# Attention phase: new order and pacing of the filler work, some stores moved to the ScalarE DMA queue, fewer and wider Q/K loads, delayed output stores

A Trainium2 kernel in Tile, reviewed for correctness before it was run.

## The reference

~~~python
import math
import jax, jax.numpy as jnp
from jax import lax
import numpy as np
D_MODEL = 1024
BATCH = 1
SEQ = 1024
DEPTH = 1
MEM_LEN = 256
MAX_POS_OFFSET = 1024
ML_HEADS = 4
ML_DQK = 128
ML_DV = 256
ML_CHUNK = 64
ML_CONV = 4
DA_HEADS = 8
DA_DHEAD = 64
DA_DV = 2 * DA_DHEAD
Q_BLOCK = 128
ROPE_THETA = 10000.0
XA_HEADS = 4
XA_DHEAD = D_MODEL // XA_HEADS
FFN_HIDDEN = -(-8 * D_MODEL // (3 * 256)) * 256
ALPHA = (2.0 * DEPTH) ** 0.25
BETA = (8.0 * DEPTH) ** -0.25
LN_EPS = 1e-5
ML_QK_W = 2 * ML_HEADS * ML_DQK
ML_V_W = ML_HEADS * ML_DV
ML_O_W = ML_HEADS * ML_DV
ML_IF_W = 2 * ML_HEADS
DA_Q_W = DA_HEADS * 2 * DA_DHEAD
DA_K_W = DA_HEADS * 2 * DA_DHEAD
DA_V_W = DA_HEADS * DA_DV
GATE_W = 2 * D_MODEL
IN_SIZES = (ML_QK_W, ML_V_W, ML_O_W, ML_IF_W, DA_Q_W, DA_K_W, DA_V_W, GATE_W)
IN_DIM = ML_QK_W + ML_V_W + ML_O_W + ML_IF_W + DA_Q_W + DA_K_W + DA_V_W + GATE_W
F_GATE_OFFSET = ML_QK_W + ML_V_W + ML_O_W + ML_HEADS
kernel_name = 'hybrid_mlstm_diffattn_gated_deepnorm'
def layer_norm(x, g, b):
    xf = x.astype(jnp.float32)
    mu = xf.mean(-1, keepdims=True)
    var = jnp.square(xf - mu).mean(-1, keepdims=True)
    return ((xf - mu) * lax.rsqrt(var + LN_EPS) * g + b).astype(x.dtype)
def head_layer_norm(h, g):
    mu = h.mean(-1, keepdims=True)
    var = jnp.square(h - mu).mean(-1, keepdims=True)
    return (h - mu) * lax.rsqrt(var + LN_EPS) * g
def head_rms_norm(h, g):
    hf = h.astype(jnp.float32)
    return hf * lax.rsqrt(jnp.square(hf).mean(-1, keepdims=True) + LN_EPS) * g
def causal_dwconv(x, w, b):
    K, C = w.shape
    y = lax.conv_general_dilated(x, w[:, None, :], window_strides=(1,), padding=((K - 1, 0),),
                                 dimension_numbers=('NWC', 'WIO', 'NWC'), feature_group_count=C)
    return y + b
def rope(x, pos):
    half = x.shape[-1] // 2
    inv = ROPE_THETA ** (-jnp.arange(half, dtype=jnp.float32) / half)
    ang = pos.astype(jnp.float32)[..., None] * inv
    cos = jnp.cos(ang)[:, :, None, :]
    sin = jnp.sin(ang)[:, :, None, :]
    x1, x2 = x[..., :half], x[..., half:]
    return jnp.concatenate([x1 * cos - x2 * sin, x2 * cos + x1 * sin], axis=-1).astype(x.dtype)
def mlstm_chunkwise(q, k, v, i_pre, f_pre):
    B, S, H, dk = q.shape
    dv = v.shape[-1]
    L = ML_CHUNK
    nc = S // L
    f32 = jnp.float32
    def chunks(t):
        return t.astype(f32).reshape(B, nc, L, H, t.shape[-1]).transpose(1, 0, 3, 2, 4)
    def gchunks(t):
        return t.astype(f32).reshape(B, nc, L, H).transpose(1, 0, 3, 2)
    qc = chunks(q) * (dk ** -0.5)
    kc, vc = chunks(k), chunks(v)
    ic = gchunks(i_pre)
    lfc = jax.nn.log_sigmoid(gchunks(f_pre))
    causal = jnp.tril(jnp.ones((L, L), dtype=bool))
    def step(carry, inp):
        C, n, m = carry
        qb, kb, vb, ib, lfb = inp
        bcum = jnp.cumsum(lfb, axis=-1)
        dmat = bcum[..., :, None] - bcum[..., None, :] + ib[..., None, :]
        dmat = jnp.where(causal, dmat, -jnp.inf)
        inter = bcum + m[..., None]
        m_row = jnp.maximum(inter, dmat.max(-1))
        w_inter = jnp.exp(inter - m_row)
        w_intra = jnp.exp(dmat - m_row[..., None])
        qk = jnp.einsum('bhtd,bhsd->bhts', qb, kb) * w_intra
        num = (w_inter[..., None] * jnp.einsum('bhtd,bhdv->bhtv', qb, C)
               + jnp.einsum('bhts,bhsv->bhtv', qk, vb))
        den = w_inter * jnp.einsum('bhtd,bhd->bht', qb, n) + qk.sum(-1)
        h = num / jnp.maximum(jnp.abs(den), jnp.exp(-m_row))[..., None]
        b_last = bcum[..., -1]
        g = b_last[..., None] - bcum + ib
        m_new = jnp.maximum(b_last + m, g.max(-1))
        decay = jnp.exp(b_last + m - m_new)
        ws = jnp.exp(g - m_new[..., None])
        C_new = decay[..., None, None] * C + jnp.einsum('bhs,bhsd,bhsv->bhdv', ws, kb, vb)
        n_new = decay[..., None] * n + jnp.einsum('bhs,bhsd->bhd', ws, kb)
        return (C_new, n_new, m_new), h
    init = (jnp.zeros((B, H, dk, dv), f32), jnp.zeros((B, H, dk), f32), jnp.zeros((B, H), f32))
    _, hs = lax.scan(step, init, (qc, kc, vc, ic, lfc))
    return hs.transpose(1, 0, 3, 2, 4).reshape(B, S, H, dv)
def diff_attention(q, k, v, lam):
    B, S, H, _, d = q.shape
    dv = v.shape[-1]
    nb = S // Q_BLOCK
    qb = q.reshape(B, nb, Q_BLOCK, H, 2, d).transpose(1, 0, 3, 4, 2, 5)
    kt = k.transpose(0, 2, 3, 1, 4)
    vt = v.transpose(0, 2, 1, 3)
    kpos = jnp.arange(S)
    scale = d ** -0.5
    def block(args):
        qi, i = args
        s = jnp.einsum('bhcqd,bhckd->bhcqk', qi, kt).astype(jnp.float32) * scale
        qpos = i * Q_BLOCK + jnp.arange(Q_BLOCK)
        s = jnp.where(kpos[None, :] <= qpos[:, None], s, -jnp.inf)
        p = jax.nn.softmax(s, axis=-1)
        a = p[:, :, 0] - lam * p[:, :, 1]
        return jnp.einsum('bhqk,bhkv->bhqv', a.astype(vt.dtype), vt)
    o = lax.map(block, (qb, jnp.arange(nb)))
    return o.transpose(1, 0, 3, 2, 4).reshape(B, S, H, dv)
def setup_inputs(seed: int = 0) -> dict:
    key = jax.random.key(seed)
    ks = jax.random.split(key, 32)
    def nrm(i, shape, scale):
        return jax.random.normal(ks[i], shape, jnp.float32) * scale
    D, F = D_MODEL, FFN_HIDDEN
    x = nrm(0, (BATCH, SEQ, D), 1.0)
    mem = nrm(1, (BATCH, MEM_LEN, D), 1.0)
    offs = jax.random.randint(ks[2], (BATCH, 1), 0, MAX_POS_OFFSET, dtype=jnp.int32)
    positions = offs + jnp.arange(SEQ, dtype=jnp.int32)[None, :]
    w_in = nrm(3, (DEPTH, D, IN_DIM), D ** -0.5)
    b_in = nrm(4, (DEPTH, IN_DIM), 0.02)
    b_in = b_in.at[:, F_GATE_OFFSET:F_GATE_OFFSET + ML_HEADS].add(jnp.linspace(3.0, 6.0, ML_HEADS))
    conv_w = nrm(5, (DEPTH, ML_CONV, ML_QK_W), ML_CONV ** -0.5)
    conv_b = nrm(6, (DEPTH, ML_QK_W), 0.02)
    ml_norm_w = 1.0 + nrm(7, (DEPTH, ML_HEADS * ML_DV), 0.02)
    lam_q1 = nrm(8, (DEPTH, DA_DHEAD), 0.1)
    lam_k1 = nrm(9, (DEPTH, DA_DHEAD), 0.1)
    lam_q2 = nrm(10, (DEPTH, DA_DHEAD), 0.1)
    lam_k2 = nrm(11, (DEPTH, DA_DHEAD), 0.1)
    da_norm_w = 1.0 + nrm(12, (DEPTH, DA_HEADS * DA_DV), 0.02)
    w_proj_a = nrm(13, (DEPTH, ML_V_W, D), ML_V_W ** -0.5)
    w_proj_b = nrm(14, (DEPTH, DA_V_W, D), DA_V_W ** -0.5)
    w_mix_out = nrm(15, (DEPTH, D, D), BETA * D ** -0.5)
    ln1_g = 1.0 + nrm(16, (DEPTH, D), 0.02)
    ln1_b = nrm(17, (DEPTH, D), 0.02)
    w_xq = nrm(18, (DEPTH, D, XA_HEADS * XA_DHEAD), D ** -0.5)
    w_xk = nrm(19, (DEPTH, D, XA_HEADS * XA_DHEAD), D ** -0.5)
    w_xv = nrm(20, (DEPTH, D, XA_HEADS * XA_DHEAD), D ** -0.5)
    w_xo = nrm(21, (DEPTH, XA_HEADS * XA_DHEAD, D), BETA * (XA_HEADS * XA_DHEAD) ** -0.5)
    ln2_g = 1.0 + nrm(22, (DEPTH, D), 0.02)
    ln2_b = nrm(23, (DEPTH, D), 0.02)
    w_ffn_gate = nrm(24, (DEPTH, D, F), D ** -0.5)
    w_ffn_up = nrm(25, (DEPTH, D, F), D ** -0.5)
    w_ffn_down = nrm(26, (DEPTH, F, D), BETA * F ** -0.5)
    ln3_g = 1.0 + nrm(27, (DEPTH, D), 0.02)
    ln3_b = nrm(28, (DEPTH, D), 0.02)
    return {'x': x, 'mem': mem, 'positions': positions, 'w_in': w_in, 'b_in': b_in,
            'conv_w': conv_w, 'conv_b': conv_b, 'ml_norm_w': ml_norm_w,
            'lam_q1': lam_q1, 'lam_k1': lam_k1, 'lam_q2': lam_q2, 'lam_k2': lam_k2,
            'da_norm_w': da_norm_w, 'w_proj_a': w_proj_a, 'w_proj_b': w_proj_b,
            'w_mix_out': w_mix_out, 'ln1_g': ln1_g, 'ln1_b': ln1_b,
            'w_xq': w_xq, 'w_xk': w_xk, 'w_xv': w_xv, 'w_xo': w_xo, 'ln2_g': ln2_g, 'ln2_b': ln2_b,
            'w_ffn_gate': w_ffn_gate, 'w_ffn_up': w_ffn_up, 'w_ffn_down': w_ffn_down,
            'ln3_g': ln3_g, 'ln3_b': ln3_b}
def reference(x, mem, positions, w_in, b_in, conv_w, conv_b, ml_norm_w, lam_q1, lam_k1, lam_q2,
              lam_k2, da_norm_w, w_proj_a, w_proj_b, w_mix_out, ln1_g, ln1_b, w_xq, w_xk, w_xv,
              w_xo, ln2_g, ln2_b, w_ffn_gate, w_ffn_up, w_ffn_down, ln3_g, ln3_b):
    B, S, D = x.shape
    M = mem.shape[1]
    offsets = [int(o) for o in np.cumsum(IN_SIZES)[:-1]]
    for l in range(DEPTH):
        proj = jnp.einsum('bsd,de->bse', x, w_in[l]) + b_in[l]
        ml_qk, ml_v, ml_o, ml_if, da_q, da_k, da_v, gates = jnp.split(proj, offsets, axis=-1)
        qk = jax.nn.silu(causal_dwconv(ml_qk, conv_w[l], conv_b[l]))
        mq, mk = jnp.split(qk, 2, axis=-1)
        h = mlstm_chunkwise(mq.reshape(B, S, ML_HEADS, ML_DQK), mk.reshape(B, S, ML_HEADS, ML_DQK),
                            ml_v.reshape(B, S, ML_HEADS, ML_DV),
                            ml_if[..., :ML_HEADS], ml_if[..., ML_HEADS:])
        h = head_layer_norm(h, ml_norm_w[l].reshape(ML_HEADS, ML_DV)).reshape(B, S, ML_V_W)
        y_a = (jax.nn.sigmoid(ml_o) * h).astype(x.dtype) @ w_proj_a[l]
        dq = rope(da_q.reshape(B, S, DA_HEADS * 2, DA_DHEAD), positions).reshape(B, S, DA_HEADS, 2, DA_DHEAD)
        dk = rope(da_k.reshape(B, S, DA_HEADS * 2, DA_DHEAD), positions).reshape(B, S, DA_HEADS, 2, DA_DHEAD)
        dvv = da_v.reshape(B, S, DA_HEADS, DA_DV)
        lam_init = 0.8 - 0.6 * math.exp(-0.3 * l)
        lam = (jnp.exp(jnp.sum(lam_q1[l] * lam_k1[l]).astype(jnp.float32))
               - jnp.exp(jnp.sum(lam_q2[l] * lam_k2[l]).astype(jnp.float32)) + lam_init)
        o = diff_attention(dq, dk, dvv, lam)
        o = head_rms_norm(o, da_norm_w[l].reshape(DA_HEADS, DA_DV)) * (1.0 - lam_init)
        y_b = o.reshape(B, S, DA_V_W).astype(x.dtype) @ w_proj_b[l]
        g_a, g_b = jnp.split(jax.nn.sigmoid(gates), 2, axis=-1)
        mix = (g_a * y_a + g_b * y_b) @ w_mix_out[l]
        x = layer_norm(ALPHA * x + mix, ln1_g[l], ln1_b[l])
        xq = (x @ w_xq[l]).reshape(B, S, XA_HEADS, XA_DHEAD)
        xk = (mem @ w_xk[l]).reshape(B, M, XA_HEADS, XA_DHEAD)
        xv = (mem @ w_xv[l]).reshape(B, M, XA_HEADS, XA_DHEAD)
        s = jnp.einsum('bqhd,bkhd->bhqk', xq, xk).astype(jnp.float32) * (XA_DHEAD ** -0.5)
        p = jax.nn.softmax(s, axis=-1)
        xo = jnp.einsum('bhqk,bkhd->bqhd', p.astype(xv.dtype), xv).reshape(B, S, XA_HEADS * XA_DHEAD)
        x = layer_norm(ALPHA * x + xo @ w_xo[l], ln2_g[l], ln2_b[l])
        hid = jax.nn.silu(x @ w_ffn_gate[l]) * (x @ w_ffn_up[l])
        x = layer_norm(ALPHA * x + hid @ w_ffn_down[l], ln3_g[l], ln3_b[l])
    return x
_first_inputs = setup_inputs
def setup_inputs(seed=0):
    import zlib
    import numpy as np
    out = dict(_first_inputs(seed))
    spreads = {}
    factors = {'conv_b': 8.0,
     'ml_norm_w': 8.0,
     'lam_k1': 8.0,
     'lam_q2': 8.0,
     'da_norm_w': 8.0,
     'ln1_g': 2.742,
     'ln1_b': 2.761,
     'ln2_g': 2.712,
     'ln2_b': 2.798,
     'ln3_g': 3.117,
     'ln3_b': 2.74}
    for name, (base, spread) in spreads.items():
        noise = np.random.default_rng([zlib.crc32(name.encode()), seed]).standard_normal(out[name].shape)
        drawn = base * np.exp(spread * noise) if base else spread * noise
        out[name] = __import__('jax').numpy.asarray(drawn.astype(out[name].dtype))
    for name, factor in factors.items():
        out[name] = (out[name] * factor).astype(out[name].dtype)
    return out
_narrow_inputs = setup_inputs
def setup_inputs(seed=0):
    out = dict(_narrow_inputs(seed))
    wider = {'ml_norm_w': 5.23, 'da_norm_w': 3.61, 'ln3_g': 3.51, 'ln3_b': 3.51}
    for name, times in wider.items():
        mean = out[name].mean()
        out[name] = (mean + times * (out[name] - mean)).astype(out[name].dtype)
    return out
_drawn_inputs = setup_inputs
def setup_inputs(seed=0):
    import zlib
    import numpy as np
    out = dict(_drawn_inputs(seed))
    spreads = {}
    factors = {}
    for name, (base, spread) in spreads.items():
        noise = np.random.default_rng([zlib.crc32(name.encode()), seed]).standard_normal(out[name].shape)
        drawn = base * np.exp(spread * noise) if base else spread * noise
        out[name] = __import__('jax').numpy.asarray(drawn.astype(out[name].dtype))
    for name, factor in factors.items():
        out[name] = (out[name] * factor).astype(out[name].dtype)
    return out
~~~

## The kernel before

This version passed the check below.

Parts that the change does not touch are left out, as marked.

~~~python
import heapq
import math
from collections import deque
from contextlib import ExitStack
import numpy as np
import concourse.bass as bass
import concourse.tile as tile
from concourse import mybir
from concourse._compat import with_exitstack
F = mybir.dt.float32
R = mybir.dt.float32r
I32 = mybir.dt.int32
AF = mybir.ActivationFunctionType
OP = mybir.AluOpType
AX = mybir.AxisListType
PSUM = bass.MemoryType.PSUM
DRAM = bass.MemoryType.DRAM
T = 1024
D = 1024
KT = 8
FT = 22
NQ = FT // 2
PLAN_L = (("s", "v"), None)
ALPHA = 2.0 ** 0.25
LAM_INIT = 0.8 - 0.6 * math.exp(-0.3 * 0)
EPS = 1e-5
BIG = 1e30
NEG = -1e30
AHEAD = 200
X_AT = (3, 4, 6, 7, 9, 10, 12, 13)
NROPE = 4
NRAW = 4
AHEAD_T = 80
NG_A = 5
FILL_0 = ("P0", "V0", "G0")
FILL = (("P1", "P2", "q0", "G0"), ("V2", "P3", "q1", "G0"), ("P4", "q2", "G0", "G0"), ("V4", "P5", "q3", "G0"),
        ("P6", "v0", "G0", "G0", "G0"), ("V6", "P7", "v1", "G0"), ("v2", "v3", "G0", "h0", "h1", "h2", "h3", "Y0"), ("Y4",))
QUANTA = {"P": 32, "V": 32, "G": 16, "q": 8, "v": 8, "h": 0, "Y": 64}
PUMPS = 60
PUMP_S = 1
PUMP_T = 2
PUMP_O = 2
LAG_O = 5
LAG_LN = 24
NT = 6
CUT = 640
LAG_B = (25, 25)
LAG_B0 = 30
AHEAD_U = 150
LN2_POOL = (0, 1)
HALVES = (slice(0, 512), slice(512, 1024))
LAG_SM = 14
AHEAD_S = 100
class Weave:
# ... lines 55 to 61 left out
    def add(self, name, gen):
        self.queue.append((name, gen))
    def later(self, quanta, fn):
        heapq.heappush(self.due, (self.t + quanta, self.n, fn))
        self.n += 1
# ... lines 67 to 90 left out
    def flush(self):
        while self.due:
            heapq.heappop(self.due)[2]()
def bcast(ap, n):
    return bass.AP(tensor=ap.tensor, offset=ap.offset, ap=[[0, 128], [1, n]])
@with_exitstack
def hybrid_layer(ctx: ExitStack, tc: tile.TileContext, a: dict, out: bass.AP):
    nc = tc.nc
    V, S, G, PE = nc.vector, nc.scalar, nc.gpsimd, nc.tensor
    dma = nc.sync.dma_start
    cst = ctx.enter_context(tc.tile_pool(name="cst", bufs=1))
    wp = ctx.enter_context(tc.tile_pool(name="wp", bufs=3))
    xp = ctx.enter_context(tc.tile_pool(name="xp", bufs=4))
    ps = ctx.enter_context(tc.tile_pool(name="ps", bufs=4, space=PSUM))
    dr = ctx.enter_context(tc.tile_pool(name="dr", bufs=1, space=DRAM))
    ctx.enter_context(tc.manual_schedule(engines={mybir.EngineType.PE}))
    W = Weave()
    turn = {"h": 0, "l": 0, "plan": None}
    hi_plan = ["s", "g"]
    lo_plan = ["v", "v", "v", "g"]
    def to_hi(dst, src, eng=None):
        if eng is None:
            eng = hi_plan[turn["h"] % len(hi_plan)]
            turn["h"] += 1
        if eng == "s":
            S.activation(dst, src, AF.Copy)
        elif eng == "g":
            G.tensor_scalar(dst, src, 1.0, 0.0, op0=OP.mult, op1=OP.add)
        else:
            V.tensor_copy(dst, src)
    def to_lo(dst, src, hi, eng=None):
        if eng is None:
            eng = lo_plan[turn["l"] % len(lo_plan)]
            turn["l"] += 1
        (V if eng == "v" else G).tensor_tensor(dst, src, hi.bitcast(F), op=OP.subtract)
    def mm(o, l, r, start=False, stop=False):
        PE.matmul(o, l, r, start=start, stop=stop, skip_group_check=True)
# ... lines 128 to 131 left out
    def load_w(src, pool=None):
        with tc.high_priority(offset=AHEAD):
            raw = (pool or wp).tile([128, 1024], F, tag="wraw", name="wraw", bufs=NRAW if pool else 3)
            n = int(np.prod(src.shape[1:]))
            dst = raw[:, :n]
            if len(src.shape) == 3:
                dst = dst.rearrange("p (k c) -> p k c", k=src.shape[1])
            dma(dst, src)
        return raw
    def split_w(src, pool=None):
        n = src.shape[-1]
        eh, el = turn["plan"] or (None, None)
        hi = (pool or wp).tile([128, 512], R, tag="whi", name="whi", bufs=6 if pool else 4)
        lo = (pool or wp).tile([128, 512], R, tag="wlo", name="wlo", bufs=6 if pool else 4)
        with tc.high_priority(offset=AHEAD):
            to_hi(hi[:, :n], src, eh)
            to_lo(lo[:, :n], src, hi[:, :n], el)
        return hi, lo
    def split_all(src, n=1024, pool=None):
        return [split_w(src[:, s:min(s + 512, n)], pool) for s in range(0, n, 512)]
    def cut(pair, c0, c1):
        return pair[0][:, c0:c1], pair[1][:, c0:c1]
    def acc_tile(name="acc"):
        return ps.tile([128, 512], F, tag="acc", name=name, bufs=3)
    def sm_tile(name="sm"):
        return ps.tile([128, 512], F, tag="sm", name=name, bufs=5)
# ... lines 158 to 167 left out
    def g_tm(wsrc, nk, units, evac):
        w = []
        for g0 in range(0, nk, 4):
            gn = min(4, nk - g0)
            w += split_all(load_w(wsrc[:, g0:g0 + gn, :]), gn * 256)
        for u, ((ah, al), c0) in enumerate(units):
            acc = acc_tile()
            for k in range(nk):
                wk = cut(w[k // 2], (k % 2) * 256, (k % 2) * 256 + 256)
                for i in range(2):
                    c = slice(c0 + i * 128, c0 + i * 128 + 128)
                    mm3(acc[:, i * 256:(i + 1) * 256], (ah[:, k, c], al[:, k, c]), wk,
                        k == 0 and i == 0, k == nk - 1)
                yield
            evac(u, acc)
    def big4(pool, tag, bufs):
        return [(pool.tile([128, 8, 512], R, tag=tag, name="bh", bufs=bufs),
                 pool.tile([128, 8, 512], R, tag=tag, name="bl", bufs=bufs)) for _ in range(2)]
    def load_slab(dst, k, src, pool=None):
        raw = load_w(src, pool)
        for h in range(2):
            hs = slice(h * 512, (h + 1) * 512)
            to_hi(dst[h][0][:, k, :], raw[:, hs])
            to_lo(dst[h][1][:, k, :], raw[:, hs], dst[h][0][:, k, :])
    def both(acts):
        return [(acts[u // 2], (u % 2) * 256) for u in range(4)]
    def half(act):
        return [(act, 0), (act, 256)]
    kv_d = dr.tile([2, 2, 8, 128, 256], F, name="kv_d")
    qk_d = dr.tile([4, 128, 8, 256], F, name="qk_d")
    vo_d = dr.tile([4, 128, 8, 256], F, name="vo_d")
    hT_d = dr.tile([2, 8, 128, 1024], F, name="hT_d")
    oT_d = dr.tile([8, 128, 1024], F, name="oT_d")
    g_d = dr.tile([16, 128, 1024], F, name="g_d")
    rq_d = dr.tile([8, 2, 2, 128, 1024], F, name="rq_d")
    row_d = dr.tile([2, 32, 128], F, name="row_d")
    dec_d = dr.tile([1, 32], F, name="dec_d")
    xT = big4(xp, "big", 4)
    with tc.tile_pool(name="mp", bufs=1, reuse_waits="tile") as mp:
        memr = mp.tile([128, 8, 256], F, name="memr")
        mem = (mp.tile([128, 8, 256], R, name="memh"), mp.tile([128, 8, 256], R, name="meml"))
        def g_kv(i, f):
            def ev(j, acc):
                e = mp.tile([128, 2, 256], R, tag="ev", name="ev", bufs=6)
# ... lines 212 to 224 left out
        with tc.high_priority(offset=AHEAD):
            w0 = mp.tile([128, 1024], F, tag="wraw", name="wraw", bufs=NRAW)
# ... lines 227 to 232 left out
        for k in range(0, 8, 2):
            if k % 4 == 0:
                turn["plan"] = ("v", "v")
                first.append(split_w(w0[:, k * 128:k * 128 + 512], mp))
                turn["plan"] = None
            with tc.high_priority(offset=AHEAD):
                to_hi(mem[0][:, k:k + 2, :], memr[:, k:k + 2, :], "s")
                to_lo(mem[1][:, k:k + 2, :], memr[:, k:k + 2, :], mem[0][:, k:k + 2, :], "v")
        W.drain()
    ident = cst.tile([128, 128], F, name="ident")
    dma(ident, a["c_ident"])
    mhalf = cst.tile([128, 8], F, name="mhalf")
    V.memset(mhalf, -0.5)
    epsc = cst.tile([128, 1], F, name="epsc")
    V.memset(epsc, EPS)
    bfm = cst.tile([128, 48], F, name="bfm")
    dma(bfm, a["b_fm"])
    ngate = cst.tile([128, 16], F, name="ngate")
    V.tensor_scalar(ngate, bfm[:, 32:48], -1.0, None, op0=OP.mult)
    dag = cst.tile([128, 8], F, name="dag")
    dma(dag, a["dag"])
    V.tensor_scalar(dag, dag, 1.0 - LAM_INIT, None, op0=OP.mult)
    invf = cst.tile([128, 2], F, name="invf")
    dma(invf, a["c_inv"])
    pio2 = cst.tile([128, 1], F, name="pio2")
    V.memset(pio2, math.pi / 2)
    nlam = cst.tile([128, 1], F, name="nlam")
    with tc.tile_pool(name="lt", bufs=1, reuse_waits="tile") as lt:
        lamv = lt.tile([128, 4, 64], F, name="lamv")
        dma(lamv, bass.AP(tensor=a["lam"].tensor, offset=a["lam"].offset, ap=[[0, 128], [64, 4], [1, 64]]))
        lsum = lt.tile([128, 2], F, name="lsum")
        lprod = lt.tile([128, 64], F, name="lprod")
# ... lines 265 to 267 left out
        lexp = lt.tile([128, 2], F, name="lexp")
# ... lines 269 to 272 left out
    rp = rope_stack.enter_context(tc.tile_pool(name="rp", bufs=1, side="right", reuse_waits="tile"))
    cmask = rp.tile([128, 512], F, name="cmask")
    dma(cmask, a["c_cmask"])
    ones = rp.tile([128, 128], R, name="ones")
    V.tensor_scalar(ones, cmask[:, 0:128], 1.0, 1.0 / 128, op0=OP.mult, op1=OP.add)
    cosT = rp.tile([128, 1024], F, tag="tab", name="cosT", bufs=2)
    sinT = rp.tile([128, 1024], F, tag="tab", name="sinT", bufs=2)
    res = {}
    with tc.tile_pool(name="ap", bufs=1, reuse_waits="tile") as A:
        ltbig = A.tile([128, 128], F, name="ltbig")
        dma(ltbig, a["c_ltbig"])
        bhalf = A.tile([128, 48], F, name="bhalf")
        V.tensor_scalar(bhalf, bfm, 0.5, None, op0=OP.mult)
        cw = A.tile([128, 32], F, name="cw")
        dma(cw, a["cw"])
        cb = A.tile([128, 8], F, name="cb")
        dma(cb, a["cb"])
        mlg = A.tile([128, 8], F, name="mlg")
        dma(mlg, a["mlg"])
        gtok = A.tile([128, 8, 8], F, name="gtok")
        bif = A.tile([32, 2], F, name="bif")
        dma(bif, a["b_if"])
        bv = A.tile([128, 1024], F, name="bv")
        dma(bv, bcast(a["b_v"], 1024))
        def g_proj_qk(h, which):
            t_ = which * 4 + h
            pad = A.tile([128, 1027], F, tag="pad", name="pad", bufs=2)
            V.memset(pad[:, 0:3], 0.0)
# ... lines 301 to 303 left out
            y = A.tile([128, 1024], F, tag="y", name="y", bufs=4)
            V.tensor_scalar(y, pad[:, 0:1024], cw[:, t_ * 4:t_ * 4 + 1], cb[:, t_:t_ + 1], op0=OP.mult, op1=OP.add)
            for j in range(1, 4):
                V.scalar_tensor_tensor(y, pad[:, j:j + 1024], cw[:, t_ * 4 + j:t_ * 4 + j + 1], y,
                                       op0=OP.mult, op1=OP.add)
            sc = 0.5 * (128 ** -0.5 if which == 0 else 1.0)
            for j in range(2):
                th = A.tile([128, 512], F, tag="th", name="th", bufs=2)
# ... lines 312 to 314 left out
                V.tensor_tensor(yj, yj, th, op=OP.mult)
            res["qk"[which], h] = y
        def g_first():
            v = A.tile([128, 8, 257], F, tag="v", name="v", bufs=2)
            G.memset(v[:, :, 256:257], 1.0)
            acc = [acc_tile() for _ in range(3)] + [sm_tile() for _ in range(5)]
            for k in range(KT):
                if k % 3 == 0:
                    raw = load_w(a["wv0"][:, k:min(k + 3, KT), :])
                w = split_w(raw[:, (k % 3) * 264:(k % 3) * 264 + 264])
                for i in range(8):
                    xh, xl = xT[i // 4]
                    c = slice((i % 4) * 128, (i % 4) * 128 + 128)
                    mm3(acc[i][:, :264], (xh[:, k, c], xl[:, k, c]), cut(w, 0, 264), k == 0, k == KT - 1)
                    if i % 2 == 1:
# ... lines 330 to 334 left out
        def g_proj_v(h):
            v = A.tile([128, 8, 257], F, tag="v", name="v", bufs=2)
# ... lines 337 to 342 left out
        def g_proj_o(h, d):
            t_ = 8 + h * 2 + d
            og = A.tile([128, 1024], F, tag="og", name="og", bufs=3)
# ... lines 346 to 351 left out
        def g_gate(i, pool, tag, bufs):
            def ev(j, acc):
                gt = pool.tile([128, 512], F, tag=tag, name="gt", bufs=bufs)
                if i < NG_A:
                    res["act2"] = S.activation(gt, acc, AF.Tanh, scale=0.5, bias=bhalf[:, 32 + i:33 + i]).ins
                elif i < 8:
                    S.activation(gt, acc, AF.Exp, scale=-1.0, bias=ngate[:, i:i + 1])
                else:
                    S.activation(gt, acc, AF.Identity, bias=bfm[:, 32 + i:33 + i])
                dma(g_d[i][:, j * 512:(j + 1) * 512], gt)
            yield from g_fm(a["wfm"][32 + i], xT, ev)
        def mlstm(h):
            q, k, v = res["q", h], res["k", h], res["v", h]
            Mb = A.tile([128, 8, 128], F, tag="Mb", name="Mb")
            dma(Mb.rearrange("p c t -> p (c t)"), bcast(row_d[0, h * 8:h * 8 + 8], 1024))
            wib = A.tile([128, 1024], F, tag="wib", name="wib")
            dma(wib, bcast(row_d[1, h * 8:h * 8 + 8], 1024))
            G.tensor_tensor(Mb, Mb, ltbig[:, None, :].to_broadcast([128, 8, 128]), op=OP.add)
            G.tensor_tensor(wib, wib, q, op=OP.mult)
            kw = A.tile([128, 8, 128], F, tag="kw", name="kw")
            hn = A.tile([128, 8, 257], F, tag="hn", name="hn")
            pT = []
            for g in range(2):
# ... lines 375 to 384 left out
                wT = A.tile([128, 512], F, tag="wT", name="wT", bufs=2)
                for c in range(4):
                    cc = 4 * g + c
                    cs = slice(c * 128, (c + 1) * 128)
                    mm(sp[:, cs], k[:, cc * 128:(cc + 1) * 128], q[:, cc * 128:(cc + 1) * 128], c == 0, True)
                    res["act"] = S.activation(wT[:, cs], Mb[:, cc, :], AF.Exp, scale=-1.0,
                                              bias=tok[:, h * 8 + cc:h * 8 + cc + 1]).ins
                pt = A.tile([128, 512], F, tag="pT", name="pT", bufs=2)
# ... lines 393 to 395 left out
            C = [None]
            for cc in range(8):
                if cc < 7:
                    kv = sm_tile("kv")
                    mm(kv[:, :257], kw[:, cc, :], v[:, cc, :], True, True)
                    Cn = A.tile([128, 257], F, tag="C", name="C", bufs=3)
# ... lines 402 to 407 left out
                    yield 2
                nm = sm_tile("nm")
                mm(nm[:, :257], pT[cc // 4][:, (cc % 4) * 128:(cc % 4) * 128 + 128], v[:, cc, :], True, cc == 0)
                if cc > 0:
                    mm(nm[:, :257], wib[:, cc * 128:(cc + 1) * 128], C[cc], stop=True)
                S.activation(hn[:, cc, :], nm[:, :257], AF.Copy)
                yield 3
            st = A.tile([128, 8, 6], F, tag="st", name="st", bufs=2)
            mv = A.tile([128, 8, 2], F, tag="mv", name="mv", bufs=2)
# ... lines 417 to 420 left out
            rd = A.tile([128, 8], F, tag="rd", name="rd", bufs=2)
            V.scalar_tensor_tensor(rd, hn[:, :, 256], -1.0, hn[:, :, 256], op0=OP.mult, op1=OP.max)
            V.tensor_tensor(rd, rd, tok[:, 64 + h * 8:72 + h * 8], op=OP.max)
            V.reciprocal(rd, rd)
            rs = A.tile([128, 8], F, tag="rs", name="rs", bufs=2)
# ... lines 426 to 434 left out
            for d in range(2):
                for g in range(2):
# ... lines 437 to 439 left out
                    hs = A.tile([128, 512], F, tag="wT", name="hs", bufs=2)
                    hp = A.tile([128, 2, 512], R, tag="hst", name="hp", bufs=2)
# ... lines 442 to 453 left out
        addA(0)
        W.ensure("v0")
        posi = A.tile([128, 1024], I32, tag="y", name="posi", bufs=4)
        dma(posi, bcast(a["pos"], 1024))
        ang = A.tile([128, 1024], F, tag="y", name="ang", bufs=4)
        V.tensor_copy(ang, posi)
        V.tensor_scalar(ang, ang, invf[:, 0:1], None, op0=OP.mult)
        nq = A.tile([128, 1024], F, tag="y", name="nq", bufs=4)
        MAGIC = 12582912.0
# ... lines 463 to 467 left out
        V.scalar_tensor_tensor(ang, nq, -C2, ang, op0=OP.mult, op1=OP.add)
        V.tensor_scalar(ang, ang, 3.1415925, -3.1415925, op0=OP.min, op1=OP.max)
        S.activation(sinT, ang, AF.Sin, scale=invf[:, 1:2])
        V.scalar_tensor_tensor(ang, ang, -1.0, ang, op0=OP.mult, op1=OP.max)
        S.activation(cosT, ang, AF.Sin, scale=-1.0, bias=pio2)
        gall = A.tile([32, 12, 128], F, tag="hn", name="gall")
# ... lines 474 to 480 left out
        rowi = A.tile([4, 1024], F, tag="hst", name="rowi", bufs=2)
        dma(rowi.rearrange("h (c t) -> h c t", c=8), gi)
        gy = gall[:, 2, :]
        V.scalar_tensor_tensor(gy, gf, -1.0, gf, op0=OP.mult, op1=OP.max)
        S.activation(gy, gy, AF.Exp, scale=-1.0)
        S.activation(gy, gy, AF.Ln, bias=1.0)
        glf = gall[:, 3, :]
        V.scalar_tensor_tensor(glf, gf, 0.0, gy, op0=OP.min, op1=OP.subtract)
        rowlf = A.tile([4, 1024], F, tag="y", name="rowlf", bufs=4)
        dma(rowlf.rearrange("h (c t) -> h c t", c=8), glf)
        mext = A.tile([4, 1152], F, name="mext", tag="v", bufs=2)
        V.memset(mext[:, 127:128], 0.0)
        V.tensor_tensor_scan(mext[:, 128:], rowlf, rowi, 0.0, op0=OP.add, op1=OP.max)
        gm = gall[:, 4, :]
        dma(gm, mext[:, 128:].rearrange("h (c t) -> h c t", c=8))
        gmp = A.tile([32, 1], F, name="gmp")
# ... lines 497 to 507 left out
        gnl = A.tile([32, 1], F, name="gnl")
# ... lines 509 to 516 left out
        decb = A.tile([128, 32], F, name="decb")
        dma(decb, bass.AP(tensor=dec_d.tensor, offset=dec_d.offset, ap=[[0, 128], [1, 32]]))
        tok = A.tile([128, 96], F, name="tok")
        W.drain()
# ... lines 521 to 534 left out
    with tc.tile_pool(name="bp", bufs=1, reuse_waits="tile") as B:
        def g_rope(h, which):
            t_ = 16 + 8 * which + h
            def ev(j, acc):
                js = slice(j * 512, (j + 1) * 512)
                raw = B.tile([128, 512], F, tag="rope", name="raw", bufs=NROPE)
                rot = B.tile([128, 512], F, tag="rope", name="rot", bufs=NROPE)
                S.activation(raw, acc, AF.Identity, bias=bfm[:, t_:t_ + 1])
                V.stream_shuffle(rot, raw, [i ^ 16 for i in range(32)])
                V.tensor_tensor(raw, raw, cosT[:, js], op=OP.mult)
                G.tensor_tensor(rot, rot, sinT[:, js], op=OP.mult)
                V.tensor_tensor(raw, raw, rot, op=OP.add)
                to_hi(rot.bitcast(R), raw, "s")
                dma(rq_d[h, which, 0][:, js], rot)
                V.tensor_tensor(raw.bitcast(R), raw, rot, op=OP.subtract)
                dma(rq_d[h, which, 1][:, js], raw)
            yield from g_fm(a["wfm"][t_], xT, ev)
        def load_qk(h):
            t = [[B.tile([128, 1024], R, tag=f"{n}{c}", name=f"{n}{c}") for c in range(2)] for n in ("Q", "K", "klo")]
            for j in range(2):
                js = slice(j * 512, (j + 1) * 512)
                for n in range(3):
                    for c in range(2):
                        for r in range(2):
                            part = r if n == 0 else n - 1
                            dma(t[n][c][r * 64:r * 64 + 64, js].bitcast(F),
                                rq_d[h, min(n, 1), part][c * 64:c * 64 + 64, js])
            return t
        def g_vB(pr):
            bvd = B.tile([128, 256], F, tag="bvd", name="bvd", bufs=1)
            dma(bvd, bcast(a["b_v"][1024 + pr * 256:1280 + pr * 256], 256))
            vh = [B.tile([128, 8, 128], R, tag="vh", name="vh", bufs=3) for _ in range(2)]
            vl = [B.tile([128, 8, 128], R, tag="vl", name="vl", bufs=3) for _ in range(2)]
            def ev(u, acc):
                vt = B.tile([128, 2, 256], F, tag="rope", name="vt", bufs=NROPE)
                V.tensor_tensor(vt, acc.rearrange("p (i c) -> p i c", i=2),
# ... lines 571 to 580 left out
        def scores(h, g, qk):
            out_ = []
            for i in (2 * g, 2 * g + 1):
# ... lines 584 to 587 left out
                e = [B.tile([128, 1024], F, tag=f"e{c}", name=f"e{c}", bufs=4 - 2 * c) for c in range(2)]
                mx = B.tile([128, 2], F, tag="mx", name="mx", bufs=3)
                su = B.tile([128, 2], F, tag="ssum", name="ssum", bufs=3)
                for c in range(2):
                    run = None
                    for j, (c0, c1) in enumerate(cuts):
                        w = c1 - c0
                        sp = sm_tile("sp")
                        qs = slice(i * 128, (i + 1) * 128)
                        mm(sp[:, :w], qk[0][c][:, qs], qk[1][c][:, c0:c1], start=True)
                        mm(sp[:, :w], qk[0][c][:, qs], qk[2][c][:, c0:c1], stop=True)
                        if j < len(cuts) - 1:
                            run = B.tile([128, 1], F, tag="run", name="run", bufs=2)
                            V.tensor_scalar(e[c][:, c0:c1], sp[:, :w], -0.125, None, op0=OP.mult, op1=OP.min,
                                            accum_out=run)
                        else:
                            V.tensor_tensor_reduce(e[c][:, c0:c1], sp[:, :w], cmask[:, 512 - w:512], scale=-0.125,
                                                   scalar=BIG if run is None else run, op0=OP.add, op1=OP.min,
                                                   accum_out=mx[:, c:c + 1])
                        yield PUMP_S
# ... lines 608 to 615 left out
        def values(h, g):
# ... lines 617 to 620 left out
            def pv(kp, pair_):
                lastp = kp == g
                for kk in range(2):
                    kt = 2 * kp + kk
                    if lastp and kk == 1:
                        o, c0, c1 = op_[:, 128:256], 256, 384
                    else:
                        o, c0, c1 = op_[:, 0:256], kk * 256, kk * 256 + 256
                    mm3(o, (vv[0][:, kt, :], vv[1][:, kt, :]), cut(pair_, c0, c1), kt == 0, lastp and kk == 1)
            for kp in range(g + 1):
                tp = sm_tile("tp")
                w = 384 if kp == g else 512
                for kk in range(2):
                    kc = slice((2 * kp + kk) * 128, (2 * kp + kk + 1) * 128)
                    if kp == g and kk == 1:
                        PE.transpose(tp[:, 256:384], ab[1][:, kc], ident)
# ... lines 637 to 639 left out
                th_ = B.tile([128, 512], R, tag="ath", name="ath", bufs=3)
                tl_ = B.tile([128, 512], R, tag="atl", name="atl", bufs=2)
                with tc.high_priority(offset=AHEAD_T):
                    to_hi(th_[:, :w], tp[:, :w], "s")
                    to_lo(tl_[:, :w], tp[:, :w], th_[:, :w], "v")
# ... lines 645 to 651 left out
            sq = B.tile([128, 256], F, tag="sq", name="sq", bufs=2)
            S.activation(sq, op_[:, :256], AF.Square)
            sqp = [B.tile([128, 256], R, tag=f"sq{j}", name="sqp") for j in range(2)]
            to_hi(sqp[0], sq, "g")
            to_lo(sqp[1], sq, sqp[0], "v")
            of = B.tile([128, 256], F, tag="of", name="of", bufs=1)
            S.activation(of, op_[:, :256], AF.Copy, scale=dag[:, h:h + 1])
            def norm():
                ss = sm_tile("ss")
                mm(ss[:, :256], ones, sqp[0], start=True)
                mm(ss[:, :256], ones, sqp[1], stop=True)
                rt = B.tile([128, 256], F, tag="sq", name="rt", bufs=2)
                S.activation(rt, ss[:, :256], AF.Ln, bias=epsc)
                S.activation(rt, rt, AF.Exp, scale=-0.5)
                G.tensor_tensor(of, of, rt, op=OP.mult)
                dma(oT_d[h][:, g * 256:(g + 1) * 256], of)
            W.later(LAG_O, norm)
            yield PUMP_O
        def kv_pair(i, h):
            with tc.high_priority(offset=AHEAD):
                hi = B.tile([128, 512], R, tag="kvh", name="kvh", bufs=2)
                lo = B.tile([128, 512], R, tag="kvl", name="kvl", bufs=2)
                for j, t_ in enumerate((hi, lo)):
                    dma(t_.bitcast(F).rearrange("p (d c) -> p d c", d=2),
                        kv_d[i, j, 2 * h:2 * h + 2].rearrange("d p c -> p d c"))
            return hi, lo
        def spill(acc, dst):
            e = B.tile([128, 512], F, tag="rope", name="ev", bufs=NROPE)
            S.activation(e, acc, AF.Copy)
            dma(dst, e.rearrange("p (b c) -> p b c", b=2))
        def g_qk(h):
            kv = kv_pair(0, h)
            w = [split_all(load_w(a["wxqT"][2 * h + d])) for d in range(2)]
            for kp in range(4):
                acc = acc_tile()
                for i in range(2):
                    k = 2 * kp + i
                    for d in range(2):
                        mm3(acc[:, i * 256:(i + 1) * 256], cut(w[d][k // 4], (k % 4) * 128, (k % 4) * 128 + 128),
# ... lines 691 to 704 left out
        def attention():
# ... lines 706 to 721 left out
            yield from values(*late)
        def g_load(part):
            if part == 0:
                res["hT"] = big4(xp, "big", 4)
            hT = res["hT"]
            ks = slice(2 * part, 2 * part + 2)
            for h in range(2):
                for i in range(2):
# ... lines 730 to 735 left out
        def gate(i, pool, tag):
            gt = pool.tile([128, 1024], F, tag=tag, name="gt", bufs=2)
            dma(gt, g_d[i])
            if NG_A <= i < 8:
                S.activation(gt, gt, AF.Ln, bias=1.0)
                S.activation(gt, gt, AF.Exp, scale=-1.0)
                return gt
            if i >= 8:
                S.activation(gt, gt, AF.Tanh, scale=0.5)
            G.tensor_scalar(gt, gt, 0.5, 0.5, op0=OP.mult, op1=OP.add)
            return gt
        def g_ya(f):
            gt = gate(f, rp, "tab")
            def ev(j, acc):
                V.tensor_tensor(gt[:, j * 512:(j + 1) * 512], acc, gt[:, j * 512:(j + 1) * 512], op=OP.mult)
            yield from g_fm(a["wpa"][f], res["hT"], ev)
            dma(g_d[f], gt)
        def add_fill(nm, h):
            if nm[0] == "G":
                W.add("g", g_gate(next(gates), B, "rope", NROPE))
            elif nm[0] == "P":
                addB(h)
            elif nm[0] == "V":
                W.add(nm, g_vB(h // 2))
            elif nm[0] == "h":
                W.add("hT", g_load(h))
            elif nm[0] == "Y":
                add_ya(range(h, h + 4))
            elif nm[0] == "q":
                W.add("q", g_qk(h))
            else:
                W.add("v", g_vo(h))
        for nm in FILL_0:
            add_fill(nm, int(nm[1]))
        W.drain()
        steps, share, left = attention(), 0.0, 0.0
        h = 0
        for nm in FILL[0]:
            add_fill(nm, int(nm[1]))
        share = sum(QUANTA[nm[0]] for nm in FILL[0]) / PUMPS
        for n in steps:
            if n is None:
                h += 1
                for nm in FILL[h] if h < 8 else ():
                    add_fill(nm, int(nm[1]))
                share = sum(QUANTA[nm[0]] for nm in FILL[h]) / PUMPS if h < 8 else 0
                continue
            left += n * share
            W.pump(int(left))
            left -= int(left)
        W.pump(LAG_O)
        W.flush()
    with tc.tile_pool(name="mrg", bufs=1, reuse_waits="tile") as Mg:
        oT = big4(Mg, "oT", 4)
        for k in range(KT):
            load_slab(oT, k, oT_d[k], Mg)
        W.drain()
        rope_stack.close()
        def g_yb(f, mix):
            gt = gate(8 + f, Mg, "gt")
            ma = Mg.tile([128, 1024], F, tag="ma", name="ma", bufs=2)
            dma(ma, g_d[f])
            def ev(j, acc):
                js = slice(j * 512, (j + 1) * 512)
                V.tensor_tensor(gt[:, js], acc, gt[:, js], op=OP.mult)
                V.tensor_tensor(gt[:, js], gt[:, js], ma[:, js], op=OP.add)
                to_hi(mix[j][0][:, f, :], gt[:, js], "s")
                to_lo(mix[j][1][:, f, :], gt[:, js], mix[j][0][:, f, :], "v")
            yield from g_fm(a["wpb"][f], oT, ev)
        mix = big4(xp, "big", 4)
# ... lines 806 to 808 left out
    zp = ctx.enter_context(tc.tile_pool(name="zp", bufs=1, reuse_waits="tile"))
    z = [zp.tile([128, 1024], F, name=f"z{i}") for i in range(8)]
    for i in range(8):
        dma(z[i], a["x"][i * 128:(i + 1) * 128, :])
    X = ctx.enter_context(tc.tile_pool(name="xq", bufs=1, side="right", reuse_waits="tile"))
    def temp(name):
        return X.tile([128, 512], F, tag="t", name=name, bufs=NT)
    l_stack = ExitStack()
    L = l_stack.enter_context(tc.tile_pool(name="lp", bufs=1, reuse_waits="tile"))
    def ln_rows(n):
        g_ = L.tile([128, 1024], F, tag="lng", name="lng", bufs=1)
        b_ = L.tile([128, 1024], F, tag="lnb", name="lnb", bufs=1)
# ... lines 821 to 823 left out
    def small(n, w):
        return zp.tile([128, w], F, tag=n, name=n, bufs=3)
    def rsqrt(var):
        rs = small("lrs", 1)
        with tc.high_priority(offset=AHEAD_U):
            G.tensor_tensor(rs, var, mhalf[:, 0:1], op=OP.pow)
        return rs
    def norm_mul(zt, mu, gb, cols, dst=None):
        for js in cols:
            V.scalar_tensor_tensor((dst if dst is not None else zt)[:, js], zt[:, js], mu, gb[0][:, js], op0=OP.subtract, op1=OP.mult)
    def norm_add(zt, rs, gb, cols):
        for js in cols:
            V.scalar_tensor_tensor(zt[:, js], zt[:, js], rs, gb[1][:, js], op0=OP.mult, op1=OP.add)
    def layer_norm(zt, gb, pool=False):
        st = zp.tile([128, 2, 6], F, tag="lst", name="lst", bufs=2)
# ... lines 839 to 847 left out
        if pool:
            js = HALVES[1]
            G.tensor_scalar(zt[:, js], zt[:, js], rs, 0.0, op0=OP.mult, op1=OP.add)
            G.tensor_tensor(zt[:, js], zt[:, js], gb[1][:, js], op=OP.add)
    def to_feature(i, dst):
        zt = z[i]
        c = slice((i % 4) * 128, (i % 4) * 128 + 128)
        for g in range(2):
            tp = sm_tile("tp")
            for k in range(4):
                PE.transpose(tp[:, k * 128:(k + 1) * 128], zt[:, (4 * g + k) * 128:(4 * g + k + 1) * 128], ident)
            t3 = tp.rearrange("p (k c) -> p k c", k=4)
            to_hi(dst[0][:, 4 * g:4 * g + 4, c], t3, "s")
            to_lo(dst[1][:, 4 * g:4 * g + 4, c], t3, dst[0][:, 4 * g:4 * g + 4, c], "v")
    def pair(pool, tag, name, bufs):
        return (pool.tile([128, 8, 512], R, tag=tag, name=name + "h", bufs=bufs),
                pool.tile([128, 8, 512], R, tag=tag, name=name + "l", bufs=bufs))
    def g_add(wsrc, act, h, b, gb, dst=None):
        def ev(u, acc):
            for i in range(2):
# ... lines 868 to 870 left out
                if b == 3:
                    layer_norm(z[ti], gb, 0 if dst else LN2_POOL[h])
                    if dst:
                        W.later(LAG_LN + 8 * i, lambda ti=ti: to_feature(ti, dst))
                    elif i:
                        W.later(LAG_B[u] if h else LAG_B0, lambda: to_blocks(h, u))
        yield from g_tm(wsrc, KT, half(act), ev)
    gb1 = ln_rows(0)
# ... lines 879 to 886 left out
    def g_sc(hh, h, x_, dst):
        def ev(u, acc):
            with tc.high_priority(offset=AHEAD_S):
                mx = zp.tile([128, 2], F, tag="xmx", name="xmx", bufs=4)
                V.tensor_reduce(mx, acc.rearrange("p (i c) -> p i c", i=2), axis=AX.X, op=OP.max)
                V.tensor_scalar(mx, mx, -0.0625, None, op0=OP.mult)
                e = temp("xe").rearrange("p (i c) -> p i c", i=2)
                su = zp.tile([128, 2], F, tag="xsu", name="xsu", bufs=4)
# ... lines 895 to 900 left out
            def tr():
# ... lines 902 to 906 left out
                t3 = tp.rearrange("p (k c) -> p k c", k=2)
                c = slice(u * 256, u * 256 + 256)
                to_hi(dst[0][:, 2 * hh:2 * hh + 2, c], t3, "s")
                to_lo(dst[1][:, 2 * hh:2 * hh + 2, c], t3, dst[0][:, 2 * hh:2 * hh + 2, c], "v")
            W.later(LAG_SM, tr)
        yield from g_tm(qk_d[hh], KT, half(x_), ev)
    pT = [pair(xp, "big", "pt", 4), None]
# ... lines 914 to 920 left out
    def blocks(pool):
        r = []
        for i in range(2):
            big = xp.tile([128, 8, 512], R, tag="big", name="xb", bufs=4).rearrange("p a b -> p (a b)")
            big = big.rearrange("p (n k c) -> p n k c", n=4, k=4)
            ext = pool.tile([128, 3, 4, 256], R, tag=f"ext{i}", name="xe")
            r.append([big[:, n] for n in range(4)] + [ext[:, n] for n in range(3)])
        return r
    x2 = [blocks(X), None]
    def tt(dst, x_, y_, op):
        V.tensor_tensor(dst, x_, y_, op=op)
    def put(h, n, c, src, elo):
        if len(src.shape) == 2:
# ... lines 934 to 936 left out
    def diff_tile():
        return X.tile([128, 512], F, tag="d", name="d", bufs=2).rearrange("p (k c) -> p k c", k=4)
    def to_blocks(h, p):
# ... lines 940 to 947 left out
        b11, b21, b12, b22 = tps
        c = slice(p * 128, p * 128 + 128)
        if h == 1:
            for n, b in enumerate((b11, b21, b22, b12)):
# ... lines 952 to 969 left out
    def block_sums(p, late):
        c = slice(p * 128, p * 128 + 128)
        def part(n, i):
            return x2[1][i][n][:, :, c].bitcast(F)
        t, u = diff_tile(), diff_tile()
        if late:
            tt(t, part(3, 0), part(0, 0), OP.subtract)
            tt(u, part(3, 1), part(0, 1), OP.subtract)
            tt(t, t, u, OP.add)
            put(1, 3, c, t, "g")
            return
        tt(t, part(2, 0), part(3, 0), OP.subtract)
        tt(u, part(2, 1), part(3, 1), OP.subtract)
        tt(t, t, u, OP.add)
# ... lines 984 to 1003 left out
    Fp = ctx.enter_context(tc.tile_pool(name="fp", bufs=1, reuse_waits="tile"))
    x2[1] = blocks(Fp)
    hid = (Fp.tile([128, 2, 1024], R, name="hidh"), Fp.tile([128, 2, 1024], R, name="hidl"))
    hid2 = [[x_[0].rearrange("p k c -> p (k c)").rearrange("p (f c) -> p f c", f=2) for x_ in x2[h]]
            for h in range(2)]
    def g_seven(wsrc, q, halves, evac):
        raw = [load_w(wsrc[2 * q + i]) for i in range(2)]
        a11, a12, a21, a22 = (r[:, s:s + 512] for r in raw for s in (0, 512))
        with tc.high_priority(offset=AHEAD):
            s1 = X.tile([128, 512], F, tag="s1", name="s1")
# ... lines 1014 to 1144 left out
    def g_last():
        w = last_w()
        gb = X.tile([128, 2, 1024], F, tag="ext0", name="ln3")
        for j in range(2):
            dma(gb[:, j, :], bcast(a["ln"][4 + j], 1024))
        junk = X.tile([128, 3, 1024], F, tag="ext1", name="junk")
# ... lines 1151 to 1260 left out
def kernel(**inputs):
# ... lines 1262 to 1266 left out
    for name, arr in lay_out(inputs).items():
        arrays[f"in_{name}_dram"] = arr
        aps[name] = nc.dram_tensor(f"in_{name}_dram", arr.shape, mybir.dt.from_np(arr.dtype),
                                   kind="ExternalInput").ap()
    out = nc.dram_tensor("out_0_dram", (T, D), F, kind="ExternalOutput").ap()
# ... lines 1272 to 1276 left out
~~~

## The change

The change rebalances the work woven between the differential-attention steps. The cross-attention fillers (`q`, `v`) and the `Y` projections move to other heads, and `QUANTA` and the new `QUANTA_7` set a new pace for the last two heads. Gate, spill and rope high-part stores are issued from ScalarE, so they no longer sit in the sync queue. `load_qk` fetches both 64-partition halves in one DMA, with smaller first chunks so that scores can start early, and the store of `of` is issued `LAG_ST` quanta later so that it does not hold up other loads.

~~~diff
--- before.py
+++ after.py
@@ -32,16 +32,18 @@
 NRAW = 4
 AHEAD_T = 80
 NG_A = 5
 FILL_0 = ("P0", "V0", "G0")
-FILL = (("P1", "P2", "q0", "G0"), ("V2", "P3", "q1", "G0"), ("P4", "q2", "G0", "G0"), ("V4", "P5", "q3", "G0"),
-        ("P6", "v0", "G0", "G0", "G0"), ("V6", "P7", "v1", "G0"), ("v2", "v3", "G0", "h0", "h1", "h2", "h3", "Y0"), ("Y4",))
-QUANTA = {"P": 32, "V": 32, "G": 16, "q": 8, "v": 8, "h": 0, "Y": 64}
+FILL = (("P1", "P2", "G0"), ("V2", "P3", "q1", "G0"), ("P4", "q2", "q3", "G0", "G0"), ("V4", "P5", "q0"),
+        ("P6", "G0", "G0", "G0"), ("V6", "P7", "G0"), ("G0", "h0", "h1", "h2", "h3", "v0", "v1", "v2", "v3", "Y0", "Y4"), ())
+QUANTA = {"P": 32, "V": 32, "G": 16, "q": 8, "v": 8, "h": 0, "Y": 16}
 PUMPS = 60
+QUANTA_7 = 60
 PUMP_S = 1
 PUMP_T = 2
 PUMP_O = 2
 LAG_O = 5
+LAG_ST = 8
 LAG_LN = 24
 NT = 6
 CUT = 640
 LAG_B = (25, 25)
@@ -357,9 +359,9 @@
                 elif i < 8:
                     S.activation(gt, acc, AF.Exp, scale=-1.0, bias=ngate[:, i:i + 1])
                 else:
                     S.activation(gt, acc, AF.Identity, bias=bfm[:, 32 + i:33 + i])
-                dma(g_d[i][:, j * 512:(j + 1) * 512], gt)
+                S.dma_start(g_d[i][:, j * 512:(j + 1) * 512], gt)
             yield from g_fm(a["wfm"][32 + i], xT, ev)
         def mlstm(h):
             q, k, v = res["q", h], res["k", h], res["v", h]
             Mb = A.tile([128, 8, 128], F, tag="Mb", name="Mb")
@@ -544,22 +546,21 @@
                 V.tensor_tensor(raw, raw, cosT[:, js], op=OP.mult)
                 G.tensor_tensor(rot, rot, sinT[:, js], op=OP.mult)
                 V.tensor_tensor(raw, raw, rot, op=OP.add)
                 to_hi(rot.bitcast(R), raw, "s")
-                dma(rq_d[h, which, 0][:, js], rot)
+                S.dma_start(rq_d[h, which, 0][:, js], rot)
                 V.tensor_tensor(raw.bitcast(R), raw, rot, op=OP.subtract)
                 dma(rq_d[h, which, 1][:, js], raw)
             yield from g_fm(a["wfm"][t_], xT, ev)
         def load_qk(h):
             t = [[B.tile([128, 1024], R, tag=f"{n}{c}", name=f"{n}{c}") for c in range(2)] for n in ("Q", "K", "klo")]
-            for j in range(2):
-                js = slice(j * 512, (j + 1) * 512)
+            for c0, c1 in ((0, 256), (256, 512), (512, 1024)):
                 for n in range(3):
                     for c in range(2):
-                        for r in range(2):
-                            part = r if n == 0 else n - 1
-                            dma(t[n][c][r * 64:r * 64 + 64, js].bitcast(F),
-                                rq_d[h, min(n, 1), part][c * 64:c * 64 + 64, js])
+                        src = rq_d[h, min(n, 1), max(n - 1, 0), c * 64:c * 64 + 64, c0:c1]
+                        both_ = bass.AP(tensor=src.tensor, offset=src.offset,
+                                        ap=[[128 * 1024 if n == 0 else 0, 2], [1024, 64], [1, c1 - c0]])
+                        dma(t[n][c][:, c0:c1].bitcast(F), both_)
             return t
         def g_vB(pr):
             bvd = B.tile([128, 256], F, tag="bvd", name="bvd", bufs=1)
             dma(bvd, bcast(a["b_v"][1024 + pr * 256:1280 + pr * 256], 256))
@@ -663,9 +664,9 @@
                 rt = B.tile([128, 256], F, tag="sq", name="rt", bufs=2)
                 S.activation(rt, ss[:, :256], AF.Ln, bias=epsc)
                 S.activation(rt, rt, AF.Exp, scale=-0.5)
                 G.tensor_tensor(of, of, rt, op=OP.mult)
-                dma(oT_d[h][:, g * 256:(g + 1) * 256], of)
+                W.later(LAG_ST, lambda: dma(oT_d[h][:, g * 256:(g + 1) * 256], of))
             W.later(LAG_O, norm)
             yield PUMP_O
         def kv_pair(i, h):
             with tc.high_priority(offset=AHEAD):
@@ -677,9 +678,9 @@
             return hi, lo
         def spill(acc, dst):
             e = B.tile([128, 512], F, tag="rope", name="ev", bufs=NROPE)
             S.activation(e, acc, AF.Copy)
-            dma(dst, e.rearrange("p (b c) -> p b c", b=2))
+            S.dma_start(dst, e.rearrange("p (b c) -> p b c", b=2))
         def g_qk(h):
             kv = kv_pair(0, h)
             w = [split_all(load_w(a["wxqT"][2 * h + d])) for d in range(2)]
             for kp in range(4):
@@ -777,9 +778,9 @@
             if n is None:
                 h += 1
                 for nm in FILL[h] if h < 8 else ():
                     add_fill(nm, int(nm[1]))
-                share = sum(QUANTA[nm[0]] for nm in FILL[h]) / PUMPS if h < 8 else 0
+                share = sum(QUANTA[nm[0]] for nm in FILL[h]) / PUMPS if h < 7 else QUANTA_7 / PUMPS
                 continue
             left += n * share
             W.pump(int(left))
             left -= int(left)
~~~

## The check

The check is the build for the chip, then a run in the instruction-level simulator with its race detector on. The run must end, and the outputs must be finite and agree with the reference within bounds. The ways it can end:

A. it passes
B. a data race: two accesses to the same memory (SBUF, PSUM or DRAM) that nothing orders, a PSUM bank conflict among them
C. a semaphore race: a wait that different increments can meet, or an increment or clear that is not ordered with a wait and can change what the wait sees
D. deadlock or hang: instructions wait on each other for ever, whether the build finds the cycle, the simulator stops, or the run times out
E. NaN or inf turns up in an output or on the way
F. wrong values: finite, but they differ from the reference by more than the check allows
G. a read of memory that was never written or still holds another tile's data, or an access out of bounds
H. the build refuses the kernel: no space, an operand or instruction that the hardware rules do not allow, or a check of the builder such as low-precision accumulation
I. the chip stops the program with an error

## The review, before the run

**Filler lists (least trust).** Each filler name has to be issued as often as before, because nothing else creates that work.
- `P0..P7`, `V0/V2/V4/V6`, `q0..q3`, `v0..v3`, `h0..h3`, `Y0` and `Y4` all appear exactly once in the new lists.
- `G0` is different. Its digit means nothing: `add_fill` runs `g_gate(next(gates), B, "rope", NROPE)`, so the number of entries is the number of gates produced.
- Old count: `FILL_0` 1, then 1+1+2+1+3+1+1, which is 11. With `NG_A = 5` gates made in pool `A`, that gives all 16 rows of `g_d`.
- New count: `FILL_0` 1, then 1+1+2+0+3+1+1, which is 10. `("V4", "P5", "q0")` no longer carries a gate. `NG_A` is unchanged.
- Gates 5 to 14 are therefore produced, and `g_gate(15)` is never created.

The definition of `gates` is not shown, but the old version bounds it. It needed at least 11 values, and pool `A` plus 11 had to cover 16 rows exactly. No visible loop consumes a remainder. A late gate could not follow the first `g_ya` in any case, because `hT` takes the four `big` slots from `xT` and PE issues in written order.

The consumer is unchanged. `g_yb` calls `gate(8 + f, Mg, "gt")`, which does `dma(gt, g_d[i])`. At f = 7 this reads `g_d[15]`, 128×1024 floats that no instruction wrote. `g_ya` writes back only `g_d[0..7]`. No dependency edge can help, since there is no writer. The simulator's fill is NaN, which would pass through Tanh, `gt` and `mix` to every output row if the read itself is not refused.

**`of` with `bufs=1`.** The store now comes `LAG_O + LAG_ST` = 13 quanta after `values` ends. Across a head boundary, the next `of` can be written after about 2 + 4 + 4 = 10 pump units, or 12 quanta at head 3's share of 72/60. The new tile may thus be traced before the old store. Its first write waits for the old tile's release, which includes that store. The store depends only on the norm's matmuls, Ln/Exp and the GpSimd multiply, all traced at 5 quanta. PE order therefore closes no cycle. The lambda captures the frame of its own `values` call. `W.flush()` loops while `due` is non-empty, so a store pushed by the last norm is still issued inside pool `B`.

**`load_qk`.** For n = 0 the base is part 0 and the outer step 128·1024 reaches part 1, so rows 64–127 get the low part as before. For n = 1 and 2 the step is 0 and the part is `max(n - 1, 0)`, giving two equal halves. Chunks 0–256, 256–512 and 512–1024 cover 1024 columns. The destination is `[128, w]` against a source of `[2, 64, w]`. `dma(gm, mext[:, 128:].rearrange(...))` already mixes `[32, 128]` with `[4, 8, 128]`. A hand-built access pattern on a DRAM tile already exists in `bcast(row_d[...])`. By the Trainium skill's "DMA: Bandwidth & Descriptors", an outer dim of 2 confines the copy to two engines, which costs only speed.

**ScalarE stores.** `S.dma_start` is a legal queue with no cast. `rot`, `gt` and `e` stay tracked tiles, and the subtraction after the rope store only reads `rot`. The DRAM read-after-write edges are generated as before.

**Pacing.** `Y` really costs 64 quanta per entry, so some `g_ya` work is left when `B` closes. It uses `rp`, `wp`, `ps`, `g_d` and `res["hT"]`, and no tile of `B`. `W.drain()` in the `mrg` block finishes it before `rope_stack.close()`. `v0..v3` stand ahead of `Y` and need 16 + 32 = 48 of head 6's roughly 80 quanta, so their `B` tiles are done in time. `FILL[7]` is empty, and `h < 7` selects `QUANTA_7` from there on.

**Numerics and PSUM.** Matmul groups, flags and banks are unchanged.

The doubt that remains is whether the tools report the missing row as an unwritten read or as the NaN it delivers. The unwritten read comes first.

Chances: A 9%, B 3%, C 1%, D 4%, E 27%, F 2%, G 51%, H 2%, I 1%.

Forecast: G

## The result

The version produced NaN or inf.

~~~text
NonfiniteError: g_d_76 has 131072 nan elements, 100%
~~~

## The repair

A later version passed the same check. Against the failing version:

~~~diff
--- before.py
+++ after.py
@@ -27,19 +27,19 @@
 BIG = 1e30
 NEG = -1e30
 AHEAD = 200
 X_AT = (3, 4, 6, 7, 9, 10, 12, 13)
 NROPE = 4
 NRAW = 4
 AHEAD_T = 80
 NG_A = 5
 FILL_0 = ("P0", "V0", "G0")
-FILL = (("P1", "P2", "G0"), ("V2", "P3", "q1", "G0"), ("P4", "q2", "q3", "G0", "G0"), ("V4", "P5", "q0"),
+FILL = (("P1", "P2", "G0"), ("V2", "P3", "q1", "G0"), ("P4", "q2", "q3", "G0", "G0"), ("V4", "P5", "q0", "G0"),
         ("P6", "G0", "G0", "G0"), ("V6", "P7", "G0"), ("G0", "h0", "h1", "h2", "h3", "v0", "v1", "v2", "v3", "Y0", "Y4"), ())
 QUANTA = {"P": 32, "V": 32, "G": 16, "q": 8, "v": 8, "h": 0, "Y": 16}
 PUMPS = 60
 QUANTA_7 = 60
 PUMP_S = 1
 PUMP_T = 2
 PUMP_O = 2
 LAG_O = 5
 LAG_ST = 8
~~~

## Why

**The fault.** The number of `G0` entries decides how many gate rows are produced. `add_fill` answers every name starting with `G` with `W.add("g", g_gate(next(gates), B, "rope", NROPE))`, and the digit after the letter selects nothing.

**The count.**
- Before the change: one in `FILL_0`, then 1, 1, 2, 1, 3, 1, 1 in heads 0 to 6, which is 11. `NG_A = 5` marks the gates that take the Tanh form in `g_gate`. Read as the number made in pool `A`, it gives 5 + 11 = 16, exactly the first dimension of `g_d = dr.tile([16, 128, 1024], F, name="g_d")`.
- After the change: head 3 became `("V4", "P5", "q0")`. Its `G0` was dropped while `q0` was moved in, and no other entry gained one. The sum is 1 + (1+1+2+0+3+1+1) = 10, so 15 rows are produced.

**The read.** The consumers did not change. `g_ya` calls `gate(f, rp, "tab")` and `g_yb` calls `gate(8 + f, Mg, "gt")`, so every row of `g_d` is loaded by `dma(gt, g_d[i])`. If `gates` hands out rows in ascending order, the missing one is row 15, loaded at f = 7 in `g_yb`. No instruction writes it, so no dependency edge could delay the load.

**The message.** The simulator fills unwritten memory with NaN. One row holds 128 × 1024 = 131072 elements, which is the number in `g_d_76 has 131072 nan elements, 100%`. All of `g_d` would be 2097152. The message thus fits one whole row seen through one access. It names `g_d` and not `gt`, so the run ended at the load, before the Tanh in `gate` used the value.

**The repair.** The only change is to head 3 of `FILL`, now `("V4", "P5", "q0", "G0")`. The count is 11 again and every row has a producer, so the fault is cured, not hidden. The same change also raises head 3's `share` from 72/60 to 88/60, which only paces the filler work.

Everything else in the change stayed and passed: the ScalarE stores, the merged loads in `load_qk`, `LAG_ST`, `QUANTA_7`, and the moved `q`, `v` and `Y` entries. None of them causes this failure.

**Not settled.** The definition of `gates` and the loop that adds the first gates are left out above, so the row index 15 and the split 5 + 11 are inferred. The message gives the size of the hole, not its index.

## On a chip

Yes, though probably as wrong numbers and not as NaN: the load would bring in whatever bytes lie in that DRAM row, and the gate of one 128-feature block would be wrong for all tokens. The block then passes through `w_mix_out` into all output columns. This rests on the code and the reference; nothing shown says what an unwritten DRAM row holds on a chip.

## The review in hindsight

The review found the cause: it counted 11 `G0` entries against 10 and followed the missing row to `gate(8 + f, Mg, "gt")`. It named E as the alternative at 27% and chose G.

The step that went wrong is its last one: "The unwritten read comes first." That assumed, without a check, that the simulator refuses this read of a never-written DRAM row as an unwritten read. Its own text had the other half: "The simulator's fill is NaN".

`g_d` is a single DRAM tile, allocated once under its own name in `dr` with `bufs=1`. Other rows of it had been written, and no earlier tile is seen to share its space. The read of this float32 DRAM tile met the fill and ended in the check for non-finite values.

The review also expected the NaN, if the read went through, to pass through Tanh, `gt` and `mix` to the output. The run stopped earlier, at `g_d` itself.

## What to carry to other kernels

When a list of work items is reshuffled for pacing, count the items of each kind before and after, above all those whose label is ignored and whose target comes from an iterator such as `next(gates)`. Compare the total, with the items made elsewhere added, with the number of rows the consumer reads. The producer left out here raised no complaint from dependency tracking: a read without a writer has nothing to wait for. In this simulator a never-written row of a live DRAM tile showed up as NaN at the load.
